# A change to a kernel

A Trainium2 kernel in raw Bass. Each change is traced through the code before it is run; then its result is given, and at the end why.

## The inputs

From the reference program:

~~~python
D_MODEL = 1024
BATCH = 1
SEQ = 256
DEPTH = 2
HEAD_DIM = 64
NA_HEADS = 8
DIFF_HEADS = 4
GQA_Q_HEADS = 8
GQA_KV_HEADS = 2
BRANCH_WIDTH = 512
N_BRANCHES = 3
D_FF = 2816
GRID_W = 64
NA_WIN_ROWS = 8
NA_WIN_COLS = 16
WINDOW = 128
BLOCK = 128
T5_BUCKETS = 32
T5_MAX_DIST = 128
T5_HEADS = DIFF_HEADS + GQA_Q_HEADS
NEG_INF = -1e30
EPS = 1e-6
PROJ_SPLITS = (
    NA_HEADS * HEAD_DIM, NA_HEADS * HEAD_DIM, NA_HEADS * HEAD_DIM,
    DIFF_HEADS * 2 * HEAD_DIM, DIFF_HEADS * 2 * HEAD_DIM, DIFF_HEADS * 2 * HEAD_DIM,
    GQA_Q_HEADS * HEAD_DIM, GQA_KV_HEADS * HEAD_DIM, GQA_KV_HEADS * HEAD_DIM,
)
W_IN_COLS = sum(PROJ_SPLITS)
PROJ_OFFSETS = tuple(sum(PROJ_SPLITS[:i + 1]) for i in range(len(PROJ_SPLITS) - 1))
CHUNK = 64
N_MEM = 256
N_A_LAYERS = DEPTH // 2
N_B_LAYERS = DEPTH - N_A_LAYERS
MAIN_WIDTH = 3 * D_MODEL // 4
MEM_WIDTH = D_MODEL // 4
MIX_WIDTH = MAIN_WIDTH + MEM_WIDTH
HG_HEAD_DIM = 128
HG_HEADS = MAIN_WIDTH // HG_HEAD_DIM
MEM_HEADS = 4
def setup_inputs(seed=0):
    out = dict(first_inputs(seed))
    for name, value in second_inputs(seed + 1).items():
        if name != "x":
            out[name + "_2"] = value
    return out
def setup_inputs(seed=0):
    import zlib
    import numpy as np
    out = dict(_drawn_inputs(seed))
    spreads = {}
    factors = {'b_gate': 8.0,
     'na_rpb': 3.627,
     'diff_subln_g': 3.693,
     'gqa_sink': 8.0,
     'ffn1_norm_2': 4.724,
     'mix_norm_2': 3.891,
     'mem_norm_2': 8.0,
     'mem_q_gain_2': 8.0,
     'mem_k_gain_2': 8.0,
     'hgrn_o_gain_2': 5.566,
     'fox_q_gain_2': 25.037,
     'kv_norm_2': 8.0,
     'fox_f_bias_2': 5.952,
     'fox_k_gain_2': 21.96,
     'ffn2_norm_2': 5.561}
    for name, (base, spread) in spreads.items():
        noise = np.random.default_rng([zlib.crc32(name.encode()), seed]).standard_normal(out[name].shape)
        drawn = base * np.exp(spread * noise) if base else spread * noise
        out[name] = __import__('jax').numpy.asarray(drawn.astype(out[name].dtype))
    for name, factor in factors.items():
        out[name] = (out[name] * factor).astype(out[name].dtype)
    return out
~~~

## The kernel

This version passes the check below. Parts that the changes do not touch are left out, as marked.

~~~python
import math
from contextlib import ExitStack
import numpy as np
import concourse.bass as bass
from concourse import mybir
F32 = mybir.dt.float32
F32R = mybir.dt.float32r
ALU = mybir.AluOpType
ACT = mybir.ActivationFunctionType
AX_X = mybir.AxisListType.X
P = 128
D_MODEL = 1024
SEQ = 256
DEPTH = 2
D_FF = 2816
KT = D_MODEL // P
# ... lines 17 to 27 left out
C_ID, C_BLK, C_PRE, C_ONE, C_NAM, C_SEG, C_LEFT, C_HM, C_CAUS, C_HOT, C_GM, C_END = np.cumsum(
# ... lines 29 to 63 left out
class Place:
    def __init__(self):
# ... lines 66 to 70 left out
        self.h = 0
        self.f = 0
# ... lines 73 to 78 stand in the diff
        self.link = 0
    def use(self, bank):
# ... lines 81 to 91 left out
def mixed_transformer(nc, A, C, out):
    def k_tiles(w):
        return w.rearrange("(k p) n -> p k n", p=P)
    ffn_w = [(A["ffn_w_gate"][l, j], A["ffn_w_up"][l, j], A["ffn_w_down"][l, j])
             for l in range(DEPTH) for j in range(2)]
    ffn_w += [(A[j + "_w_gate_2"][l], A[j + "_w_up_2"][l], A[j + "_w_down_2"][l])
              for l in range(DEPTH) for j in ("ffn1", "ffn2")]
    PLAN = [("start",)]
    for l in range(DEPTH):
# ... lines 101 to 137 left out
        before = [("sums", j - 1, 0)] if j else []
# ... lines 139 to 166 left out
    rpb_tab = nc.dram_tensor("rpb_tab", [DEPTH, 120, P], F32).ap()
    gate_tab = nc.dram_tensor("gate_tab", [12, SEQ], F32).ap()
    with ExitStack() as ctx:
        def sb(name, shape, dt=F32):
            return ctx.enter_context(nc.sbuf_tensor(name, shape, dt))
        def sem(name):
            return ctx.enter_context(nc.semaphore(name))
        ring_base = (nc.sbuf_base + 31) // 32 * 32
        sb("weights", [P, RING * SLOT + 8])
        raw = nc.alloc_sbuf_tensor_at("raw", [P, RING, SLOT], F32, offset=ring_base)
# ... lines 177 to 183 stand in the diff
        accT = sb("accT", [P, 2, 2, SEQ])
        cst = sb("cst", [P, C_SEG])
        rows = sb("rows", [P, 2, P])
        cols = sb("cols", [P, 2, P])
        epsc = sb("epsc", [P, 1])
        memk = sb("memk", [P, DEPTH, 2, SEQ])
        memv = sb("memv", [P, DEPTH, TT, 2 * P])
        negm = sb("negm", [P, 2, 2, TT])
        ssum = sb("ssum", [P, 2, 2, TT])
        esnk = sb("esnk", [P, 2, 2, TT])
        rinv = sb("rinv", [P, 2, 2, TT])
        lamp = sb("lamp", [P, DEPTH, 4, HD])
        lamw = sb("lamw", [P, DEPTH, 8])
        sinkc = sb("sinkc", [P, DEPTH, 8])
        lbc = sb("lbc", [P, 4, 6])
        ARENA = 88 * 1024 + 32
# ... lines 200 to 205 stand in the diff
        sb("arena", [P, ARENA // 4])
        base = (base + 31) // 32 * 32
        def at(name, off, shape, dt=F32):
            n = 4
            for s in shape[1:]:
                n *= s
            assert off + n <= ARENA - 32, (name, off + n)
            return nc.alloc_sbuf_tensor_at(name, shape, dt, offset=base + off)
        K = 1024
        natl = at("natl", 0, [P, 2, TT, D_MODEL])
        hot = at("hot", 16 * K, [P, 1024])
        t5s = at("t5s", 20 * K, [P, 512])
        rpbp = at("rpbp", 22 * K, [P, DEPTH, P])
        hm = at("hm", 24 * K, [P, DEPTH, KT, 2 * SEQ], F32R)
        gmr = at("gmr", 56 * K, [16, P])
# ... lines 221 to 232 stand in the diff
        kdup = at("kdup", 24 * K, [P, 2, SEQ])
        vnat = at("vnat", 26 * K, [P, TT, 9 * P])
# ... lines 235 to 240 left out
        mrg = at("mrg", 59 * K, [P, KT, 2 * SEQ], F32R)
# ... lines 242 to 248 left out
        hqm = at("hqm", 26 * K, [P, 2, SEQ])
# ... lines 250 to 259 left out
        yh = at("yh", 56 * K, [P, KT, 2 * SEQ], F32R)
# ... lines 261 to 268 left out
        fk = at("fk", 46 * K, [P, 6, SEQ])
# ... lines 270 to 273 left out
        hkv = at("hkv", 58 * K, [P, KT, 2 * SEQ], F32R)
        caus = at("caus", 82 * K, [P, TT, SEQ])
        ps = ctx.enter_context(nc.psum_tensor("ps", [P, 8, 512], F32))
        ident, blk, pre, one = (cst[:, c:c + P] for c in (C_ID, C_BLK, C_PRE, C_ONE))
# ... lines 278 to 284 left out
        summed = sem("summed")
        acc_free = sem("acc_free")
# ... lines 287 to 296 left out
        filled = [sem(f"filled{i}") for i in range(8)]
        drained = [sem(f"drained{i}") for i in range(8)]
# ... lines 299 to 304 stand in the diff
        hl_hi, seg_ready = sem("hl_hi"), sem("seg_ready")
        hs_half, hn_rs, hn_mul, hg_mul = sem("hs_half"), sem("hn_rs"), sem("hn_mul"), sem("hg_mul")
# ... lines 307 to 309 left out
        id_in, cst_in, hot_in, hcst_in = sem("id_in"), sem("cst_in"), sem("hot_in"), sem("hcst_in")
# ... lines 311 to 316 left out
        mk_sq, mk_rs = sem("mk_sq"), sem("mk_rs")
# ... lines 318 to 367 left out
        def _(sp):
# ... lines 369 to 380 left out
            for kind, *arg in PLAN:
# ... lines 382 to 392 left out
                else:
                    for s in range(SLOTS[kind]):
                        load(n.g + s, (n.g + s) % RING, slot_sources(kind, arg[0] if arg else 0, s))
                        if kind == "start" and s == 2:
                            sp.dma_start(natl[:, 1], A["x"][0].rearrange("(t p) d -> p t d", p=P)).then_inc(nat_in[1], 16)
                            sp.dma_start(cst[:, C_BLK:C_SEG], C[:, C_BLK:C_SEG]).then_inc(cst_in, 16)
# ... lines 399 to 412 left out
        def _(pool):
# ... lines 414 to 424 left out
            pool.dma_start(lamp[:, :, :, :], bass.AP(lam.tensor, 0, [[0, P], [4 * HD, DEPTH], [HD, 4], [1, HD]])).then_inc(vec_in, 16)
            pool.dma_start(sinkc[:, :, :], bass.AP(A["gqa_sink"].tensor, 0, [[0, P], [8, DEPTH], [1, 8]])).then_inc(vec_in, 16)
            for l in range(DEPTH):
                pool.dma_start(rpbp[0:120, l, 48:79], A["na_rpb"][l].rearrange("h r c -> (h r) c")).then_inc(small_in, 16)
            pool.wait_ge(small_in, 16 * DEPTH)
# ... lines 430 to 479 left out
        def _(pe):
            n = Place()
            mm = nc.tensor.matmul
            def fill(b):
                if n.fill[b]:
                    pe.wait_ge(drained[b], n.fill[b])
                n.use(b)
            stats_due = []
            def statistics():
# ... lines 489 to 492 left out
                if what == "both":
                    mm(ps[:, 4, 0:SEQ], one, sqw[:, 0, :], start=True, stop=True)
                    mm(ps[:, 4, SEQ:], one, sq[:, 0, :], start=True, stop=True).then_inc(filled[4], 1)
# ... lines 496 to 503 left out
            def acc_bank(e):
                if not isinstance(e, int) or e >= 2:
                    pe.wait_ge(summed, e - 1)
# ... lines 507 to 557 left out
            def narrow_duo(g, rhs, waits, first):
# ... lines 559 to 569 left out
                narrow(range(4, KT), g + 1, 1, rhs).then_inc(slot_done, 1)
# ... lines 571 to 582 left out
            def duo(g, e, rhs, waits, first, second=4, order=tuple(range(KT))):
# ... lines 584 to 602 left out
            def turn_rows(src, cols_):
                fill(6)
                for t in range(TT):
                    for i in range(cols_):
# ... lines 607 to 614 stand in the diff
            for kind, *arg in PLAN:
                if kind == "start":
# ... lines 617 to 634 left out
                    for k in range(KT):
# ... lines 636 to 656 left out
                    def token_factors():
                        pe.wait_ge(cols_in, 1)
                        pe.wait_ge(cst_in, 16)
                        pe.wait_ge(diag_ready, 1)
                        fill(3)
                        mm(ps[:, 3, :], one, diag[:, :, :].rearrange("p a n -> p (a n)"), start=True, stop=True).then_inc(filled[3], 1)
                    def later_vectors():
# ... lines 664 to 669 left out
                        mm(ps[0:12, 5, :], relb[:, :], hot[0:32, 0:512], start=True, stop=True).then_inc(filled[5], 1)
# ... lines 671 to 679 left out
                elif kind in ("norm", "normed"):
                    n.h += 1
# ... lines 682 to 693 stand in the diff
                        for t in range(TT):
                            last = nc.tensor.transpose(ps[:, 6, t * P:(t + 1) * P], fz[:, 2, t * P:(t + 1) * P], ident)
# ... lines 696 to 704 left out
                    for s in range(FT // 2):
                        weights(n.g + s)
                        r = (n.g + s) % RING
                        if s == 0:
                            for m in range(2):
                                pe.wait_ge(summed, n.e - 1 + m)
# ... lines 711 to 716 left out
                        elif s == 5:
                            pe.wait_ge(act_lo, FT // 2 * (n.f + 1))
                            for nt in range(0, KT, 2):
# ... lines 720 to 750 left out
                elif kind == "mix":
                    e0 = n.e
                    turned_fill = {}
                    def logits(b):
                        pe.wait_ge(acc_free, e0 + {"na": 4, "diff": 10, "gqa": 15}[BATCHES[b][0][0]])
                        for i in range(2):
                            u = 2 * b + i
                            keys = kdup[:, (u - 8) // 2, :] if u >= 8 else qk[:, u, 1, :]
# ... lines 759 to 791 left out
                    for s in range(27):
                        def between():
                            if s - 1 in V_SLOTS:
                                pe.wait_ge(acc_free, e0 + 15)
# ... lines 796 to 840 left out
                elif kind == "out":
                    rhs, waits = (mrg, mrg, yh, yf)[arg[0]], h_in
                    if arg[0] == 2:
                        def waits(k):
                            if k >= 6:
                                pe.wait_ge(drained[MEM_VALUES], mem_fill[0])
                            else:
# ... lines 848 to 851 left out
                                pe.wait_ge(y_lo, DEPTH + k // 2 + 1)
                    if arg[0] == 3:
                        def tiles(s, ks):
                            for k in ks:
                                if k >= 6:
                                    pe.wait_ge(drained[2], av_fill[k - 6])
                                else:
                                    pe.wait_ge(y_lo, DEPTH + 3 + k + 1)
# ... lines 860 to 883 left out
                    elif arg[0] == 2:
# ... lines 885 to 906 left out
                        pe.wait_ge(summed, n.e)
# ... lines 908 to 916 left out
                elif kind == "hgrn":
                    e0 = n.e
                    turn_fill, cross_fill, sums_fill = {}, {}, {}
                    def head(what, hh, t):
# ... lines 921 to 963 left out
                        elif what == "sums":
                            pe.wait_ge(summed, e0 + 3 * (hh // 2) + 3)
# ... lines 966 to 976 left out
                        else:
# ... lines 978 to 982 left out
                            mm(ps[:, b, :], one, root[:, :, :].rearrange("p a n -> p (a n)"), start=True, stop=True).then_inc(filled[b], 1)
                    q1 = n.q + 1
                    def mem(what, u):
# ... lines 986 to 1007 left out
                        elif what == "values":
# ... lines 1009 to 1012 left out
                            for k in range(2):
                                for c in range(2):
                                    v = k * P + HD * c
                                    for t in range(TT):
                                        last = mm(ps[HD * c:HD * c + HD, MEM_VALUES, k * SEQ:(k + 1) * SEQ], memv[:, 0, t, v:v + HD],
# ... lines 1018 to 1026 left out
                                    if w not in (LAST_NORM, ("sums", HEADS - 1, 0)):
                                        head(*w)
# ... lines 1029 to 1035 stand in the diff
                        else:
                            narrow_slot(n.g + s, n.e + s, s, h, hooks)
# ... lines 1038 to 1041 left out
                elif kind == "kv":
                    e0 = n.e
                    duo(n.g, n.e, hkv, h_in, 6)
# ... lines 1045 to 1051 stand in the diff
                            slot(n.g + s, n.g + s, n.e + s, n.e + s, hkv, nts=(1,) if s == 6 else (0, 1), hooks={3: between})
                    n.g += 7
                    n.e += 7
                elif kind == "fox":
                    q0 = n.q
                    turned_fill, av_fill = {}, {}
                    def scores(u):
# ... lines 1059 to 1062 left out
                        queries, keys = (fqm[:, j, :], memk[:, 1, j, :]) if what == "mem" else (fq[:, j, :], fk[:, j, :])
                        for c in range(2):
                            rows_ = slice(HD * c, HD * c + HD)
                            fill(4 + c)
                            mm(ps[:, 4 + c, 0:SEQ], queries[rows_, P:], keys[rows_, :], start=True, stop=True)
                            m = SEQ if what == "mem" else P
                            mm(ps[:, 4 + c, SEQ:SEQ + m], queries[rows_, 0:P], keys[rows_, 0:m], start=True, stop=True)\
# ... lines 1070 to 1100 left out
                    for s in range(2, 7):
                        i = 2 * (s - 3)
                        def norm_of(s_):
                            if s_ == 2:
                                pe.wait_ge(summed, n.e + 2)
# ... lines 1106 to 1140 left out
        def _(act_e):
# ... lines 1142 to 1157 left out
            def mean_log():
                n.use(4)
                act_e.wait_ge(filled[4], n.fill[4])
                if stats_due and stats_due[0] == "both":
                    fn(rstd[:, 0:SEQ], ps[:, 4, 0:SEQ], ACT.Ln, bias=gain(1, R_EPS), scale=1.0 / D_MODEL)
                    fn(rstdf[:, :], ps[:, 4, SEQ:], ACT.Ln, bias=epsc[:, 0:1], scale=1.0 / D_MODEL).then_inc(drained[4], 1)
                else:
                    m = SEQ + 2 if stats_due and stats_due[0] == "values" else SEQ
                    fn(rstd[:, 0:m], ps[:, 4, 0:m], ACT.Ln, bias=epsc[:, 0:1], scale=1.0 / D_MODEL).then_inc(drained[4], 1)
# ... lines 1167 to 1173 left out
            def norm_pair(j, row, x=None, src=xT, dst=h):
                act_e.wait_ge(x_ready, (n.x if x is None else x) + j + 1)
# ... lines 1176 to 1178 left out
            def squares(j, x=None):
                act_e.wait_ge(x_ready, (n.x if x is None else x) + j + 1)
                fn(sq[:, 2 * j:2 * j + 2, :], xT[:, 2 * j:2 * j + 2, :], ACT.Square).then_inc(sq_ready, 1)
            def copy_out(g, c, e, er, only=None):
# ... lines 1183 to 1186 left out
                if only is not None:
# ... lines 1188 to 1204 left out
                    act_e.wait_ge(drained[b], n.fill[b])
                fn(dst, dst, ACT.Exp, scale=-0.5).then_inc(done, 1)
# ... lines 1207 to 1216 stand in the diff
                n.use(b)
                flat = dst[:, :, :].rearrange("p a n -> p (a n)")
# ... lines 1219 to 1229 left out
            for kind, *arg in PLAN:
                if kind == "start":
                    def token_sums(i, ts=range(TT)):
                        act_e.wait_ge(nat_in[i], 16)
                        for t in ts:
                            fn(junk[:, :], natl[:, i, t, :], ACT.Square, accum_out=ssq[:, 2 * i + t:2 * i + t + 1]).then_inc(ssq_done, 1)
                            act_e.wait_ge(ssq_done, 2 * i + t + 1)
                    def mem_pair(l, j):
# ... lines 1238 to 1240 left out
                        for i in range(2):
                            k = 2 * j + i
                            last = fn(hm[:, l, k, 0:SEQ], ps[:, 4 + j, i * SEQ:(i + 1) * SEQ], ACT.Copy,
                                      scale=gmem[:, KT * l + k:KT * l + k + 1])
# ... lines 1245 to 1267 left out
                    fn(ssq[:, :], ssq[:, :], ACT.Ln, bias=epsc[:, 0:1], scale=1.0 / D_MODEL).then_inc(ssq_done, 1)
# ... lines 1269 to 1273 left out
                    guard[0] = (acc_free, 1)
# ... lines 1275 to 1278 left out
                    guard[0] = (acc_free, 3)
                    split(4, 4)
                    n.use(3)
                    n.use(5)
                    n.use(6)
# ... lines 1284 to 1292 stand in the diff
                    n.x = 4
                elif kind == "stats":
# ... lines 1295 to 1304 left out
                elif kind == "ffn":
# ... lines 1306 to 1312 left out
                    def pair(i, j):
                        g, gr, e, er, c = n.g + 2 * i, n.g + 2 * j, n.e + 2 * i, n.e, n.c
                        act_e.wait_ge(acc_free, e + 1)
# ... lines 1316 to 1332 left out
                    if n.f == 0:
# ... lines 1334 to 1341 left out
                        fn(qm[:, :], qm[:, :], ACT.Exp, scale=-0.5).then_inc(mk_rs, 1)
# ... lines 1343 to 1383 left out
                elif kind == "mix":
# ... lines 1385 to 1415 left out
                    def gate(s):
                        if s >= 15:
                            t = accT[:, (n.c + s) % 2]
                            act_e.wait_ge(acc_free, n.e + s + 1)
# ... lines 1420 to 1425 left out
                    for s in range(27):
# ... lines 1427 to 1442 left out
                        else:
                            if s == 26:
                                Lw = Lmix[:, 0].rearrange("p c a n -> p (c a n)")
                                fn(Lw, sq[:, 4:8, :].rearrange("p a n -> p (a n)"), ACT.Square).then_inc(ho_sq, 1)
# ... lines 1447 to 1502 left out
                elif kind == "hgrn":
                    def head(what, hh, t):
# ... lines 1505 to 1526 left out
                        elif what == "sums":
# ... lines 1528 to 1534 left out
                            fn(root[:, hh % 2, :], ps[:, b, P:3 * P], ACT.Square).then_inc(drained[b], 1)
# ... lines 1536 to 1568 left out
                    for s in range(13):
# ... lines 1570 to 1586 left out
                        if s and part != 1:
                            act_e.wait_ge(summed, n.e + s + 1)
# ... lines 1589 to 1598 left out
                        if s == 1:
# ... lines 1600 to 1602 left out
                            fn(qn[:, :, :].rearrange("p a n -> p (a n)"), ps[:, b, :], ACT.Ln, bias=epsc[:, 0:1],
                               scale=1.0 / HD).then_inc(drained[b], 1)
                            logs()
# ... lines 1606 to 1612 stand in the diff
                    guard[:] = [None, None]
                    n.post += 9
# ... lines 1615 to 1617 left out
                elif kind == "kv":
                    for s in range(7):
# ... lines 1620 to 1625 left out
                            token_out(n.g + s, 2 * ((n.e + s) % 2), fv[:, :, v:v + 2 * P], rstd[:, SEQ:SEQ + 2])
                        else:
# ... lines 1628 to 1638 stand in the diff
                    n.e += 7
                    n.c += 7
                elif kind == "fox":
# ... lines 1642 to 1682 left out
                    for s in range(7):
# ... lines 1684 to 1715 left out
                        if s >= 4:
                            act_e.wait_ge(summed, n.e + s + 1)
# ... lines 1718 to 1730 left out
        def _(dve):
            n = Place()
            v = nc.vector
            def link(ins):
                n.link += 1
                ins.then_inc(dve_link, 1)
                dve.wait_ge(dve_link, n.link)
# ... lines 1738 to 1745 left out
            def add_up(dst, c, e, er, cr=None, scaled=True, root=None):
                dve.wait_ge(acc_copied, c + 1)
                v.tensor_tensor(dst, acc(er), accT[:, (c if cr is None else cr) % 2], ALU.add).then_inc(summed, 1)
                dve.wait_ge(summed, e + 1)
# ... lines 1750 to 1753 left out
                v.tensor_tensor(dst, dst, rstd2 if root is None else root, ALU.mult).then_inc(acc_free, 1)
            def token_taken(c, e):
                dve.wait_ge(acc_copied, c + 1)
                dve.wait_ge(summed, e)
                v.memset(tick[:, 0:1], 0.0).then_inc(summed, 1)
                dve.wait_ge(acc_free, e)
                v.memset(tick[:, 1:2], 0.0).then_inc(acc_free, 1)
            rstd2 = bass.AP(rstd[:, :].tensor, rstd[:, :].offset, [rstd[:, :].ap[0], [0, 2], [1, SEQ]])
            def norm_pair(j, row, src=xT, dst=h):
                dve.wait_ge(h_hi, 4 * n.h + j + 1)
                for k in (2 * j, 2 * j + 1):
                    last = v.scalar_tensor_tensor(dst[:, k, SEQ:], src[:, k, :], gain(0, row + k), dst[:, k, 0:SEQ].bitcast(F32),
                                                  ALU.mult, ALU.subtract)
                last.then_inc(h_lo, 1)
            def sum_squares(j, weighted=False):
                n.squares += 1
                dve.wait_ge(sq_ready, n.squares)
                if weighted:
                    for i in range(2):
# ... lines 1773 to 1775 left out
                        else:
                            ins = v.scalar_tensor_tensor(sqw[:, i, :], sq[:, k, :], gain(1, R_BOTH + k), sqw[:, i, :], ALU.mult, ALU.add)
                    link(ins)
                    if j == 3:
                        v.tensor_tensor(sqw[:, 0, :], sqw[:, 0, :], sqw[:, 1, :], ALU.add)
                if j:
# ... lines 1782 to 1787 stand in the diff
                dve.wait_ge(qn_rs, n.q)
                v.scalar_tensor_tensor(dst, dst, g_col, src[:, :, :], ALU.mult, ALU.mult).then_inc(qn_done, 1)
            def toeplitz(r, a):
                t = biasr[:, r, :]
                return bass.AP(t.tensor, t.offset + 3 * P - 1 - a * P, [t.ap[0], [-1, SEQ]])
            n.bias, n.masked, n.bias_in, n.y_hi, n.squares, n.exps = 0, 0, [0] * 8, 0, 0, 0
            def small_vectors():
                lam4 = lamp[:, :, :, :].rearrange("p l (a b) n -> p l a b n", b=2)
                for l in range(DEPTH):
                    link(v.tensor_tensor(lam4[:, l, :, 0, :], lam4[:, l, :, 0, :], lam4[:, l, :, 1, :], ALU.mult))
                    link(v.tensor_reduce(lamw[:, l, 0:2], lam4[:, l, :, 0, :], AX_X, ALU.add))
                    lam_init = 0.8 - 0.6 * math.exp(-0.3 * l)
                    link(v.tensor_scalar(gain(1, R_SUB + l), gain(1, R_SUB + l), 1.0 - lam_init, None, ALU.mult))
                link(v.tensor_scalar(sinkc[:, :, :], sinkc[:, :, :], -1.0, None, ALU.mult))
                halves = cols[:, 1, R_BG:R_BG + 48]
                link(v.tensor_scalar(halves, halves, 0.5, None, ALU.mult))
                both = cols[:, 1, R_BOTH:R_BOTH + KT]
                g_last = cols[:, 0, R_FINAL:R_FINAL + KT]
                g_ffn = cols[:, 0, R_FFN1:R_FFN1 + KT]
                link(v.tensor_tensor(both, g_last, g_last, ALU.mult))
                link(v.tensor_scalar(both, both, EPS, None, ALU.add))
                link(v.tensor_tensor(g_ffn, g_ffn, g_last, ALU.mult))
                link(v.memset(cols[:, 1, R_EPS:R_EPS + 1], EPS * EPS))
                lb = cols[:, 1, R_LB:R_LB + 6]
                v.tensor_tensor(lbc[:, 0, :], lb, lb, ALU.subtract).then_inc(lb_ready, 1)
                dve.wait_ge(mk_rs, 1)
                for l in range(DEPTH):
                    v.scalar_tensor_tensor(memk[:, l], memk[:, l], gain(1, R_MK + l), qm[:, l], ALU.mult, ALU.mult)
# ... lines 1816 to 1824 left out
            for kind, *arg in PLAN:
                if kind == "start":
# ... lines 1827 to 1860 left out
                    v.tensor_tensor(memk[:, 0], acc(0), accT[:, 0], ALU.add).then_inc(summed, 1)
# ... lines 1862 to 1871 left out
                    dve.wait_ge(summed, 1)
                    v.memset(tick[:, 0:1], 0.0).then_inc(summed, 1)
# ... lines 1874 to 1879 left out
                    rstdm2 = bass.AP(rstdm[:, :].tensor, rstdm[:, :].offset, [rstdm[:, :].ap[0], [0, 2], [1, SEQ]])
                    v.memset(ssum[:, 0, 0, :], 0.0).then_inc(drained[3], 1)
                    dve.wait_ge(summed, 1)
                    v.tensor_tensor(memk[:, 0], memk[:, 0], rstdm2, ALU.mult).then_inc(acc_free, 1)
                    dve.wait_ge(acc_free, 1)
                    v.memset(tick[:, 1:2], 0.0).then_inc(acc_free, 1)
# ... lines 1886 to 1890 left out
                    add_up(memk[:, 1], 2, 2, 2, scaled=False)
                    split(4, 4)
                    v.tensor_tensor(memk[:, 1], memk[:, 1], rstdm2, ALU.mult).then_inc(acc_free, 1)
# ... lines 1894 to 1899 left out
                                           ALU.mult, ALU.add).then_inc(t5_done, 1)
                    v.memset(ssum[:, 0, 1, :], 0.0).then_inc(drained[5], 1)
# ... lines 1902 to 1907 stand in the diff
                    n.x = 4
                elif kind == "stats":
# ... lines 1910 to 1917 left out
                elif kind == "ffn":
# ... lines 1919 to 1922 left out
                    def pair(i, j):
                        g, gr = n.g + 2 * i, n.g + 2 * j
                        add_up(b1, n.c + 2 * i + 1, n.e + 2 * i + 1, n.e + 1, n.c + 1)
                        dve.wait_ge(acc_free, n.e + 2 * i + 2)
# ... lines 1927 to 1931 left out
                        v.tensor_tensor(a_t[:, :, SEQ:], b1, a_t[:, :, 0:SEQ].bitcast(F32), ALU.subtract).then_inc(act_lo, 1)
# ... lines 1933 to 1941 left out
                    if arg[0] == 6:
                        dve.wait_ge(fz_log, 3)
                        v.tensor_tensor_scan(fz[:, 0, :], fz[:, 2, :], fz[:, 1, :], 0.0, ALU.add, ALU.subtract).then_inc(fl_ready, 1)
# ... lines 1945 to 1948 left out
                    def gate_rows(heads):
                        for hh in heads:
                            ins = v.scalar_tensor_tensor(fb[:, 0, hh, :], fb[:, 1, hh, :], fdn[:, 1, hh:hh + 1], caus[:, 0, :],
# ... lines 1952 to 1960 left out
                    for s in range(FT // 2):
# ... lines 1962 to 1980 left out
                        if arg[0] == 4 and 1 <= s <= 4:
                            dve.wait_ge(final_rstd, 1)
                            for k in (2 * s - 2, 2 * s - 1):
                                ins = v.scalar_tensor_tensor(xT[:, k, :], xT[:, k, :], gain(0, R_FINAL + k), rstdf[:, :],
# ... lines 1985 to 2008 left out
                elif kind == "mix":
                    l = arg[0]
                    turned_last = {}
                    def reduce(b):
                        for i in range(2):
                            kind, j, _ = BATCHES[b][i]
                            for c in range(2):
# ... lines 2016 to 2035 left out
                                if kind == "gqa":
# ... lines 2037 to 2040 left out
                                    v.tensor_scalar(esnk[:, i, c, :], m, sink, None, ALU.subtract).then_inc(l_ready, 1)
                    def scale(b):
                        for i in range(2):
# ... lines 2044 to 2055 left out
                            if kind == "diff":
                                link(ins)
                                for a in range(TT):
                                    ins = v.scalar_tensor_tensor(Lmix[:, i, 0, a, :], Lmix[:, i, 1, a, :], r[:, 1, a:a + 1],
# ... lines 2060 to 2067 left out
                    for s in range(27):
# ... lines 2069 to 2096 left out
                        elif s == 14:
# ... lines 2098 to 2104 left out
                            v.tensor_tensor(sq[:, 0, :], ps[:, b + 1, 0:SEQ], accT[:, c % 2, 1, :], ALU.add).then_inc(summed, 1)
                            dve.wait_ge(summed, e + 1)
                            v.tensor_tensor(kdup[:, :, :], kdup[:, :, :], rstd2, ALU.mult)
                            v.tensor_tensor(sq[:, 0, :], sq[:, 0, :], rstd[:, 0:SEQ], ALU.mult).then_inc(acc_free, 1)
                        else:
                            if s == 26:
                                dve.wait_ge(ho_sq, 2 * l + 2)
                                v.tensor_tensor(sub_lo[:, :], Lmix[:, 0].rearrange("p c a n -> p (c a n)"), sub_hi[:, :].bitcast(F32),
                                                ALU.subtract).then_inc(ho_lo, 1)
# ... lines 2114 to 2119 left out
                elif kind == "branch":
                    Lw = Lmix[:, 0].rearrange("p c a n -> p (c a n)")
                    d4 = sq[:, 4:8, :].rearrange("p a n -> p (a n)")
                    for s in range(6):
# ... lines 2124 to 2141 left out
                        v.scalar_tensor_tensor(gt, gt, 1.0, ps[:, b:b + 2, :].rearrange("p b (a n) -> p (b a) n", a=2),
                                               ALU.add, ALU.mult).then_inc(summed, 1)
                        dve.wait_ge(acc_free, n.e + s)
                        v.memset(ssum[:, 0, 0, :], 0.0).then_inc(acc_free, 1)
                        if s >= 2:
                            dve.wait_ge(summed, n.e + s + 1)
# ... lines 2148 to 2150 left out
                            else:
                                for m in (0, 2):
                                    v.tensor_tensor(gt[:, m:m + 2], g0_[:, m:m + 2], gt[:, m:m + 2], ALU.add).then_inc(merged, 1)
                                for m in (0, 2):
                                    dve.wait_ge(h_hi, 4 * n.h + 2 * (s - 4) + m // 2 + 1)
                                    hi = mrg[:, j + m:j + m + 2, 0:SEQ].bitcast(F32)
                                    v.scalar_tensor_tensor(mrg[:, j + m:j + m + 2, SEQ:], gt[:, m:m + 2], 0.5, hi,
                                                           ALU.mult, ALU.subtract).then_inc(h_lo, 1)
# ... lines 2159 to 2161 left out
                elif kind == "out":
# ... lines 2163 to 2171 left out
                    def residual(s):
# ... lines 2173 to 2180 left out
                        dve.wait_ge(summed, e)
                        v.memset(ssum[:, 0, 0, :], 0.0).then_inc(summed, 1)
                        dve.wait_ge(acc_free, e)
                        v.memset(ssum[:, 0, 1, :], 0.0).then_inc(acc_free, 1)
# ... lines 2185 to 2190 left out
                    for s in range(4):
                        e = n.e + s
                        x2 = xT[:, 2 * s:2 * s + 2, :]
                        if arg[0] == 3:
# ... lines 2195 to 2197 left out
                            if s:
                                dve.wait_ge(summed, e)
                            v.memset(ssum[:, 0, 0, :], 0.0).then_inc(summed, 1)
# ... lines 2201 to 2208 left out
                    if arg[0] == 3:
                        dve.wait_ge(summed, n.e + 4)
                        v.memset(ssum[:, 0, 0, :], 0.0).then_inc(acc_free, 11)
# ... lines 2212 to 2214 left out
                elif kind == "hgrn":
                    def head(what, hh, t):
# ... lines 2217 to 2222 left out
                        elif what == "decay":
# ... lines 2224 to 2229 left out
                            for lv in range(4 * t, 4 * t + 4):
# ... lines 2231 to 2236 left out
                                ins = v.tensor_tensor(d, d, kq, ALU.mult)
# ... lines 2238 to 2272 left out
                    def mem(what, u):
# ... lines 2274 to 2296 left out
                        elif what == "values":
# ... lines 2298 to 2301 left out
                            v.tensor_tensor(yb[:, :, SEQ:], ps[:, MEM_VALUES, :].rearrange("p (a n) -> p a n", a=2),
                                            yb[:, :, 0:SEQ].bitcast(F32), ALU.subtract).then_inc(drained[MEM_VALUES], 1)
# ... lines 2304 to 2329 left out
                    for s in range(13):
# ... lines 2331 to 2346 left out
                        dst = hqm[:, :, :] if s == 0 else t
# ... lines 2348 to 2354 left out
                        if s and part == 1:
# ... lines 2356 to 2358 left out
                            last.then_inc(summed, 1)
                        elif part >= 2 and s:
# ... lines 2361 to 2366 stand in the diff
                            y_lower(1)
                        if s == 2 or s >= 6:
                            split_at(s, 3)
                        if part == 2 and s:
                            dve.wait_ge(z_post, n.post)
                            q_ = hq[:, 2 * hp:2 * hp + 2, :]
                            link(v.scalar_tensor_tensor(q_, q_, 1.0, t, ALU.add, ALU.mult))
# ... lines 2374 to 2377 left out
                        if s and part == 0:
                            dve.wait_ge(z_post, n.post)
                            for i in range(2):
                                hh = 2 * hp + i
                                link(v.tensor_scalar(t[:, i, :], t[:, i, :], lbc[:, 3, hh:hh + 1], lbc[:, 2, hh:hh + 1],
# ... lines 2383 to 2385 left out
                        if s == 1:
                            qk_norm(hqm[:, :, :], gain(1, R_MQ))
# ... lines 2388 to 2397 left out
                    v.memset(ssum[:, 0, 0, :], 0.0).then_inc(acc_free, 13)
# ... lines 2399 to 2401 left out
                    n.e += 13
                    n.u += 2
# ... lines 2404 to 2409 stand in the diff
                        if s < 3:
                            add_up(fk[:, 2 * s:2 * s + 2, :], c, e, e)
                        elif s < 6:
                            token_taken(c, e)
                        else:
                            dve.wait_ge(acc_copied, c + 1)
                            v.tensor_tensor(fz[:, 0, :], ps[:, 2 * (e % 2) + 1, 0:SEQ], accT[:, c % 2, 1, :], ALU.add).then_inc(summed, 1)
                            dve.wait_ge(summed, e + 1)
                            v.tensor_tensor(fz[:, 0, :], fz[:, 0, :], rstd[:, 0:SEQ], ALU.mult).then_inc(acc_free, 1)
                            dve.wait_ge(acc_free, e + 1)
                            v.tensor_scalar(fz[:, 0, :], fz[:, 0, :], gain(1, R_FB), None, ALU.add).then_inc(fz_ready, 1)
                            dve.wait_ge(fz_ready, 1)
# ... lines 2422 to 2427 stand in the diff
                elif kind == "fox":
                    p0 = n.post
                    turned_fill = {}
                    def logits(u):
# ... lines 2432 to 2434 left out
                        for c in range(2):
# ... lines 2436 to 2441 left out
                            if what == "mem":
                                m = negm[:, u % 2, c, :]
                                link(v.tensor_reduce(m, ps[:, b, :].rearrange("p (a n) -> p a n", a=TT), AX_X, ALU.max, negate=True))
# ... lines 2445 to 2502 left out
                    for s in range(7):
# ... lines 2504 to 2519 left out
                        v.tensor_tensor(dst, src, rstd2, ALU.mult).then_inc(summed, 1)
# ... lines 2521 to 2552 left out
~~~

## The check

Each version is built for the chip and then run in the instruction-level simulator with its race detector on. The run must end, and the outputs must be finite and agree with the reference within bounds. A version can fail by a data race, a semaphore race, a deadlock, NaN or inf, wrong values, a read of memory that it has not written, or a refusal by the build. The simulator fills memory that was never written with NaN and refuses most reads of bytes that still belong to an earlier tile. The race detector takes semaphore waits and drains, with what follows from them, as order. Queue order serves between TensorE's matmuls and transposes, except in the row-tile case below; on another engine it does not order a compute instruction's write after an earlier compute instruction's read, whatever the distance. It also counts as data races, when nothing orders them, two engines on one PSUM bank and 32-partition quadrant, reads included; two matmuls from different row tiles of one tiling mode into one bank and quadrant; and two Pool instructions in which different Q7 cores both read or both write the same 16 partitions, the cores being counted from each operand's start partition. A wait on an engine's compute instruction covers its earlier compute instructions. Most reads of SBUF or PSUM bytes last written under another tensor's name are refused, padding included.

## Change 1, to the kernel above

~~~diff
--- before.py
+++ after.py
@@ -73,6 +73,7 @@
         self.s = 0
         self.u = 0
         self.q = 0
+        self.low = 0
         self.post = 0
         self.fill = [0] * 8
         self.o = 0
@@ -177,7 +178,10 @@
         wlo = nc.alloc_sbuf_tensor_at("wlo", [P, RING, SLOT], F32R, offset=ring_base)
         whi = sb("whi", [P, RING, SLOT], F32R)
         xT = sb("xT", [P, KT, SEQ])
-        sq = sb("sq", [P, KT, SEQ])
+        sq_base = (nc.sbuf_base + 31) // 32 * 32
+        sb("squares", [P, KT * SEQ + 8])
+        sq = nc.alloc_sbuf_tensor_at("sq", [P, KT, SEQ], F32, offset=sq_base)
+        sq_r = nc.alloc_sbuf_tensor_at("sq_r", [P, KT, SEQ], F32R, offset=sq_base)
         h = sb("h", [P, KT, 2 * SEQ], F32R)
         rstd = sb("rstd", [P, SEQ + 2])
         tick = sb("tick", [P, 2])
@@ -200,6 +204,7 @@
         qn_base = (nc.sbuf_base + 31) // 32 * 32
         sb("pair", [P, 2 * SEQ + 8])
         qn = nc.alloc_sbuf_tensor_at("qn", [P, 2, SEQ], F32, offset=qn_base)
+        qn_r = nc.alloc_sbuf_tensor_at("qn_r", [P, 2, SEQ], F32R, offset=qn_base)
         hll = nc.alloc_sbuf_tensor_at("hll", [P, 2, TT, P], F32R, offset=qn_base)
         relb = sb("relb", [32, 12])
         base = nc.sbuf_base
@@ -221,12 +226,15 @@
         gmem = at("gmem", 57 * K, [P, 16])
         qm = at("qm", 64 * K, [P, DEPTH, 2, SEQ])
         junk = at("junk", 68 * K, [P, D_MODEL])
+        qm_r = at("qm_r", 64 * K, [P, DEPTH, 2, SEQ], F32R)
+        junk_r = at("junk_r", 68 * K, [P, D_MODEL], F32R)
         diag = at("diag", 72 * K, [P, 4, P])
         rstdm = at("rstdm", 74 * K, [P, SEQ])
         ssq = at("ssq", 87 * K, [P, 4])
         sqw = at("sqw", 56 * K, [P, 2, SEQ])
         rstdf = at("rstdf", 58 * K, [P, SEQ])
         onat = at("onat", 0, [P, TT, D_MODEL])
+        blk_r = at("blk_r", 87 * K + 512, [P, P], F32R)
         act = at("act", 0, [P, FT, 2 * SEQ], F32R)
         qk = at("qk", 0, [P, 12, 2, SEQ])
         ymix = at("ymix", 0, [P, 12, 2 * SEQ], F32R)
@@ -299,6 +307,7 @@
         l_ready, p_exp, p_ready = sem("l_ready"), sem("p_exp"), sem("p_ready")
         y_hi, y_lo, mix_lo = sem("y_hi"), sem("y_lo"), sem("mix_lo")
         qn_sq, qn_rs, qn_done = sem("qn_sq"), sem("qn_rs"), sem("qn_done")
+        qn_low, mk_low = sem("qn_low"), sem("mk_low")
         f_gate, lf_done = sem("f_gate"), sem("lf_done")
         hx_ready, hs_ready = sem("hx_ready"), sem("hs_ready")
         ho_sq, ho_lo, ho_rs, ho_n = sem("ho_sq"), sem("ho_lo"), sem("ho_rs"), sem("ho_n")
@@ -607,8 +616,17 @@
                         last = nc.tensor.transpose(ps[:, 6, (t * cols_ + i) * P:(t * cols_ + i + 1) * P],
                                                    src[:, i, t * P:(t + 1) * P], ident)
                 last.then_inc(filled[6], 1)
-            def qk_norm(src=qn, b=7):
+            def two_parts(b, high, low):
+                fill(b)
+                mm(ps[:, b, :], blk_r[:, :], high, start=True, stop=False)
+                mm(ps[:, b, :], blk_r[:, :], low, start=False, stop=True).then_inc(filled[b], 1)
+            def qk_norm(src=qn, b=7, low=None):
                 n.q += 1
+                if low is not None:
+                    n.low += 1
+                    pe.wait_ge(qn_low, n.low)
+                    two_parts(b, src[:, :, :].rearrange("p a n -> p (a n)"), low.rearrange("p a n -> p (a n)"))
+                    return
                 pe.wait_ge(qn_sq, n.q)
                 fill(b)
                 mm(ps[:, b, :], blk, src[:, :, :].rearrange("p a n -> p (a n)"), start=True, stop=True).then_inc(filled[b], 1)
@@ -682,12 +700,14 @@
                 elif kind == "ffn":
                     duo(n.g, n.e, h, h_in, 6)
                     if n.f == 0:
-                        pe.wait_ge(mk_sq, 1)
+                        pe.wait_ge(mk_low, 1)
                         for l, b in enumerate((7, 5)):
                             fill(b)
-                            mm(ps[:, b, :], blk, qm[:, l].rearrange("p a n -> p (a n)"), start=True, stop=True).then_inc(filled[b], 1)
+                            mm(ps[:, b, :], blk_r[:, :], qm_r[:, l].rearrange("p a n -> p (a n)"), start=True, stop=False)
+                            mm(ps[:, b, :], blk_r[:, :], junk_r[:, 512 * l:512 * l + 512], start=False, stop=True)\
+                                .then_inc(filled[b], 1)
                     if arg[0] == 6:
-                        qk_norm(b=5)
+                        qk_norm(qn_r, 5, low=sq_r[:, 2:4, :])
                     def gate_totals():
                         pe.wait_ge(fl_ready, 2)
                         fill(6)
@@ -1029,7 +1049,7 @@
                     narrow_duo(n.g, h, h_in, 6)
                     for s in range(2, 13):
                         if s == 2:
-                            qk_norm()
+                            qk_norm(qn_r, low=sq_r[:, 4:6, :])
                         hooks = {2 * p + 1: (lambda p=p: turn_at(s, p)) for p in range(3)}
                         if s in (2, 5, 8):
                             token_slot(n.g + s, n.e + s, s % 2, h, hooks)
@@ -1045,7 +1065,7 @@
                     for s in range(2, 7):
                         def between():
                             if s in (3, 5):
-                                qk_norm(qn if s == 3 else sq[:, 6:8, :])
+                                qk_norm(qn_r if s == 3 else sq_r[:, 6:8, :], low=sq_r[:, 2:4, :] if s == 3 else sq_r[:, 4:6, :])
                         if 3 <= s < 6:
                             token_slot(n.g + s, n.e + s, 2 * ((n.e + s) % 2), hkv, {3: between})
                         else:
@@ -1207,10 +1227,12 @@
             def qk_norm(src, ready):
                 qk_squares(src, ready)
                 qk_roots()
-            def qk_squares(src, ready, dst=qn, free=0):
+            def qk_squares(src, ready, dst=qn, free=0, full=None):
                 act_e.wait_ge(*ready)
                 if n.q - free:
                     act_e.wait_ge(qn_done, n.q - free)
+                if full is not None:
+                    fn(full, src, ACT.Square)
                 fn(dst[:, :, :], src, ACT.Square).then_inc(qn_sq, 1)
                 n.q += 1
             def qk_roots(dst=qn, b=7):
@@ -1284,9 +1306,10 @@
                     split(5, 5)
                     token_out(3, 2, memv[:, 1], ssq)
                     guard[1] = (acc_free, 4)
-                    fn(qm[:, 0], memk[:, 0], ACT.Square)
                     act_e.wait_ge(acc_free, 3)
-                    fn(qm[:, 1], memk[:, 1], ACT.Square).then_inc(mk_sq, 1)
+                    keys = memk[:, :, :, :].rearrange("p l a n -> p (l a n)")
+                    fn(junk[:, :], keys, ACT.Square)
+                    fn(qm_r[:, :, :, :].rearrange("p l a n -> p (l a n)"), keys, ACT.Square).then_inc(mk_sq, 1)
                     n.h = 3
                     n.n = 1
                     n.g = n.e = n.c = 4
@@ -1606,7 +1629,7 @@
                             act_e.wait_ge(drained[b], n.fill[b])
                             fn(qn[:, :, :], qn[:, :, :], ACT.Exp, scale=-0.5).then_inc(qn_rs, 1)
                         if s == 0:
-                            qk_squares(hqm[:, :, :], (summed, n.e + 1))
+                            qk_squares(hqm[:, :, :], (summed, n.e + 1), qn_r)
                         elif s < 12:
                             split(n.g + s + 3, n.g + s + 3)
                     y_upper(2)
@@ -1628,11 +1651,11 @@
                             copy_out(n.g + s, n.c + s, n.e + s, n.e + s, only=1 if s == 6 else None)
                         guard[(n.c + s) % 2] = (acc_free, n.e + s + 1)
                         if s == 1:
-                            qk_squares(fk[:, 0:2, :], (acc_free, n.e + 1))
+                            qk_squares(fk[:, 0:2, :], (acc_free, n.e + 1), qn_r, full=sq[:, 2:4, :])
                         elif s == 2:
-                            qk_squares(fk[:, 2:4, :], (acc_free, n.e + 2), sq[:, 6:8, :], 1)
+                            qk_squares(fk[:, 2:4, :], (acc_free, n.e + 2), sq_r[:, 6:8, :], 1, full=sq[:, 4:6, :])
                         elif s == 5:
-                            qk_squares(fk[:, 4:6, :], (acc_free, n.e + 3), free=1)
+                            qk_squares(fk[:, 4:6, :], (acc_free, n.e + 3), qn_r, 1, full=sq[:, 2:4, :])
                         if s >= 3:
                             norm_pair(s - 3, arg[0], n.x - 4)
                     n.g += 7
@@ -1782,6 +1805,9 @@
                     link(v.tensor_tensor(sq[:, 0:2, :], sq[:, 0:2, :], sq[:, 2 * j:2 * j + 2, :], ALU.add))
                 if j == 3:
                     v.tensor_tensor(sq[:, 0, :], sq[:, 0, :], sq[:, 1, :], ALU.add).then_inc(sum_done, 1)
+            def low_part(low, full, high, squares):
+                dve.wait_ge(qn_sq, squares)
+                v.tensor_tensor(low, full, high, ALU.subtract).then_inc(qn_low, 1)
             def qk_norm(dst, g_col, src=qn, b=7):
                 n.q += 1
                 n.use(b)
@@ -1902,6 +1928,11 @@
                     dve.wait_ge(drained[6], 1)
                     split(5, 5)
                     token_taken(3, 3)
+                    dve.wait_ge(cst_in, 16)
+                    v.tensor_copy(blk_r[:, :], blk)
+                    dve.wait_ge(mk_sq, 1)
+                    v.tensor_tensor(junk_r[:, :], junk[:, :], qm[:, :, :, :].rearrange("p l a n -> p (l a n)"), ALU.subtract)\
+                        .then_inc(mk_low, 1)
                     n.use(7)
                     n.use(5)
                     n.g = n.e = n.c = 4
@@ -2361,6 +2392,11 @@
                             v.scalar_tensor_tensor(dst, src, 0.5, rstd2, ALU.mult, ALU.mult).then_inc(summed, 1)
                         else:
                             v.tensor_tensor(dst, src, rstd2, ALU.mult).then_inc(summed, 1)
+                        if s == 0:
+                            v.tensor_copy(blk_r[:, :], blk)
+                            dve.wait_ge(summed, n.e + 1)
+                            link(v.tensor_tensor(sq[:, 4:6, :], hqm[:, :, :], hqm[:, :, :], ALU.mult))
+                            low_part(sq_r[:, 4:6, :], sq[:, 4:6, :], qn[:, :, :], n.q + 1)
                         if s and part != 1:
                             n.post += 1
                         if s == 12:
@@ -2404,6 +2440,12 @@
                 elif kind == "kv":
                     for s in range(7):
                         split(n.g + s + AHEAD, n.g + s + AHEAD)
+                        if s == 0:
+                            v.tensor_copy(blk_r[:, :], blk)
+                        if s == 2:
+                            low_part(sq_r[:, 2:4, :], sq[:, 2:4, :], qn[:, :, :], n.q + 1)
+                        if s == 3:
+                            low_part(sq_r[:, 4:6, :], sq[:, 4:6, :], sq[:, 6:8, :], n.q + 2)
                         if s == 4:
                             qk_norm(fk[:, 0:2, :], gain(1, R_FK))
                         c, e = n.c + s, n.e + s
@@ -2422,6 +2464,8 @@
                             link(v.tensor_scalar(fz[:, 2, :], fz[:, 0, :], 0.0, None, ALU.min))
                         if s >= 3:
                             norm_pair(s - 3, arg[0])
+                        if s == 5:
+                            low_part(sq_r[:, 2:4, :], sq[:, 2:4, :], qn[:, :, :], n.q + 2)
                     n.g += 7
                     n.e += 7
                     n.c += 7
~~~

### Trace

1. The hunks in diff order.
 - `Place`: adds counter `n.low`.
 - Allocation: `sq` becomes a placed F32 tensor at `sq_base`, with `sq_r` (F32R) at the same offset; `qn_r` aliases `qn`.
 - Arena: `qm_r` aliases `qm` at 64K, `junk_r` aliases `junk` at 68K, `blk_r` is new at 87K+512.
 - Semaphores: `qn_low`, `mk_low`.
 - PE: `two_parts` and `qk_norm(low=...)`, two accumulating F32R matmuls into bank 7 or 5; the first ffn waits on `mk_low` and uses `qm_r`, `junk_r`; the ffn with arg 6, hgrn and kv pass `low`.
 - Activation: `qk_squares` gains `full`; start writes `junk` and `qm_r`; hgrn and kv write `qn_r`, `sq_r[:, 6:8]`, `sq[:, 2:4]` and `sq[:, 4:6]`.
 - Vector: `low_part`; start writes `blk_r` and `junk_r`; hgrn and kv rewrite `blk_r` and form the low parts.

2. Space. `blk_r` takes 128 × 4 = 512 bytes per partition, from 87K+512 to 88K. The assertion allows `off + n <= ARENA - 32`, and ARENA is 88·1024+32, so the limit is exactly 88K and it holds. `ssq` takes 16 bytes at 87K, clear of `blk_r`. `junk_r` is 4K, from 68K to 72K, and `diag` starts at 72K. `qm_r` is 2·2·256·4 = 4K, from 64K to 68K. `squares` adds 32 bytes plus rounding over the old `sq`; the growth is small.

3. Matmul operands and banks. In `two_parts` the stationary operand is `blk_r`, F32R, and both moving operands are F32R with 512 columns, which is one 2 KiB bank. The first has `start=True`, the second `start=False, stop=True`. The Trainium skill's page "PSUM — Partial Sum Buffer" says that the first clears the written bits and the second then adds. `fill(b)` stands before the pair and the `filled[b]` increment is on the second. Both use all rows, so no row tiles differ. The arithmetic is high plus (full minus high), which restores the square. This closes.

4. Counts in start. Activation writes `junk` from `keys`, then `qm_r` with `.then_inc(mk_sq, 1)`. It waits `acc_free` 3 first, and the second memory-key product comes from the vector queue's multiply into `memk[:, 1]`. Vector does `dve.wait_ge(mk_sq, 1)`, subtracts into `junk_r`, and increments `mk_low`. PE does `pe.wait_ge(mk_low, 1)` in the first ffn. Does anything wait in a ring? Activation needs `acc_free` 3, which `token_taken(3, 3)` also waits for before this point, and its later increment is issued before the `mk_sq` wait. No ring.

5. Who wrote what vector reads in start, and under which name? The writer of the high part is `fn(qm_r[:, :, :, :].rearrange("p l a n -> p (l a n)"), keys, ACT.Square).then_inc(mk_sq, 1)`. It covers all 4K at arena offset 64K under the name `qm_r`. The next reader is `v.tensor_tensor(junk_r[:, :], junk[:, :], qm[:, :, :, :].rearrange(...), ALU.subtract)`. Its third operand is `qm`, a separate tensor allocated at the same offset. The two old writes to `qm[:, 0]` and `qm[:, 1]` are removed by this same change. Vector waits `mk_sq` 1, so the read certainly follows the write through `qm_r`. Can a later write under `qm` come between? The exponent into `qm` depends on the PE result, which needs `mk_low`, the increment of this very read. So at the read every byte was last written under `qm_r`. The check refuses most reads of bytes last written under another tensor's name.

6. Is an alias perhaps the same name? `at("qm", ...)` and `at("qm_r", ...)` make two names through `alloc_sbuf_tensor_at`. Elsewhere the high part of an F32R tensor is read through its own tensor: `a_t[:, :, 0:SEQ].bitcast(F32)`, `sub_hi[:, :].bitcast(F32)`, `dst[:, k, 0:SEQ].bitcast(F32)`. The new subtraction has no such form. The other operand, `junk`, is written by `fn(junk[:, :], keys, ACT.Square)` and read as `junk`; `junk_r` is written and read by PE as `junk_r`. Those two are consistent. Only `qm` is not.

7. hgrn, s = 0. Activation writes `qn_r` by `qk_squares(hqm[:, :, :], (summed, n.e + 1), qn_r)`. Vector's `low_part(sq_r[:, 4:6, :], sq[:, 4:6, :], qn[:, :, :], n.q + 1)` waits `qn_sq` and reads `qn`. This is the same fault with another pair. The full part is written by vector itself under `sq`, with `link` before the read, so that operand closes. The root stage writes `qn` only after `filled[7]`, which follows `qn_low`, so no write races the subtraction.

8. kv counts, with q0 as the start value of `n.q`.
 - s = 2: vector waits `qn_sq` q0+1, posted by activation at its s = 1, which needs `acc_free` n.e+1 from vector's s = 0.
 - s = 3: waits q0+2, posted at activation's s = 2 after `acc_free` n.e+2, from vector's s = 1.
 - s = 4: `qk_norm` raises `n.q` to q0+1.
 - s = 5: `n.q + 2` is q0+3, posted at activation's s = 5, which needs `qn_done` for the first norm, given at vector's s = 4.
 PE takes low 1 at s = 3, low 2 at s = 5 and low 3 in the ffn with arg 6, matching vector's order. No deadlock.

9. kv reuse of `sq[:, 2:4]`. Activation rewrites it at s = 5 after waiting `qn_done` for the first norm. That norm needed bank 7 filled, so PE had finished reading `sq_r[:, 2:4]`. Ordered. The high operands at s = 2, 3 and 5 are again read as `qn`, `sq[:, 6:8, :]` and `qn` after writes through `qn_r`, `sq_r[:, 6:8, :]` and `qn_r`: three more reads under the wrong name.

10. `blk_r` rewrites. It is written in start after `cst_in` 16, and `mk_low` on a later vector instruction covers it. In hgrn and kv it is rewritten before `low_part`, whose `qn_low` PE waits on. What else uses the last 512 bytes of the arena lies in lines left out; this is not needed for the finding.

11. Weighing. Space, matmul forms, counts and the printed orders close. The reads of `qm` after `qm_r` in start, then of `qn` and `sq[:, 6:8]` in hgrn and kv, do not. The start one is met first and on every schedule, because semaphores force the write before the read. The forecast is a refused read of bytes that belong to another tensor's name.

Verdict before the run: it reads memory that it has not written, or goes out of bounds (chance of passing: 6 in 100).

### Result

The version read memory that it had not written, or went out of bounds.

~~~text
RuntimeError: Attempt to read data for sbuf tensor qm_63 (id: 45) accessed memory that's potentially conflicting with
  - qm_r_65 (line 218, 
~~~

## Trying a fix

Step 5 found this fault: `qm_63` is the subtraction's third operand, and `qm_r_65` is Activation's output name; 45 is the id of `qm_63`, and the text stops after `(line 218`. Step 9 lists the same slip in kv, step 7 in hgrn. Each read needs the writer's tensor, bitcast to F32.

~~~diff
--- before.py
+++ after.py
@@ -1932,5 +1932,5 @@
                     v.tensor_copy(blk_r[:, :], blk)
                     dve.wait_ge(mk_sq, 1)
-                    v.tensor_tensor(junk_r[:, :], junk[:, :], qm[:, :, :, :].rearrange("p l a n -> p (l a n)"), ALU.subtract)\
+                    v.tensor_tensor(junk_r[:, :], junk[:, :], qm_r[:, :, :, :].rearrange("p l a n -> p (l a n)").bitcast(F32), ALU.subtract)\
                         .then_inc(mk_low, 1)
                     n.use(7)
@@ -2397,5 +2397,5 @@
                             dve.wait_ge(summed, n.e + 1)
                             link(v.tensor_tensor(sq[:, 4:6, :], hqm[:, :, :], hqm[:, :, :], ALU.mult))
-                            low_part(sq_r[:, 4:6, :], sq[:, 4:6, :], qn[:, :, :], n.q + 1)
+                            low_part(sq_r[:, 4:6, :], sq[:, 4:6, :], qn_r[:, :, :].bitcast(F32), n.q + 1)
                         if s and part != 1:
                             n.post += 1
@@ -2444,7 +2444,7 @@
                             v.tensor_copy(blk_r[:, :], blk)
                         if s == 2:
-                            low_part(sq_r[:, 2:4, :], sq[:, 2:4, :], qn[:, :, :], n.q + 1)
+                            low_part(sq_r[:, 2:4, :], sq[:, 2:4, :], qn_r[:, :, :].bitcast(F32), n.q + 1)
                         if s == 3:
-                            low_part(sq_r[:, 4:6, :], sq[:, 4:6, :], sq[:, 6:8, :], n.q + 2)
+                            low_part(sq_r[:, 4:6, :], sq[:, 4:6, :], sq_r[:, 6:8, :].bitcast(F32), n.q + 2)
                         if s == 4:
                             qk_norm(fk[:, 0:2, :], gain(1, R_FK))
@@ -2466,5 +2466,5 @@
                             norm_pair(s - 3, arg[0])
                         if s == 5:
-                            low_part(sq_r[:, 2:4, :], sq[:, 2:4, :], qn[:, :, :], n.q + 2)
+                            low_part(sq_r[:, 2:4, :], sq[:, 2:4, :], qn_r[:, :, :].bitcast(F32), n.q + 2)
                     n.g += 7
                     n.e += 7
~~~

All five subtractions now read the high part under the name that Activation wrote, with the same bytes, dtype and waits, so no count or space total changes. The root stages still write and read `qn` and `qm` under one name. What remains is a second fault behind the first: another tensor over `blk_r` or `sq` in left-out lines, or an unordered rewrite there. The printed orders close, so passing is more likely than not. Chance of passing: 72 in 100.

The patched version passed the check.

The run confirms that the five renamed reads, together, let the kernel pass; it tested none of them alone, and the patched version was not run on a chip. The patch only quiets the check: addresses, bytes and waits are as before, and nothing of the change is given up. The forecast's words on the root stages rest partly on left-out lines, since the first write into `qm` there is not printed.

## Why change 1 failed

The rule is the check's own: most reads of bytes last written under another tensor's name are refused. Before the change activation wrote `qm[:, 0]` and `qm[:, 1]` and the matmul read `qm[:, l]`, one name throughout.

Only the checker objects. The address, the bytes and the 4-byte size are the same under both names, and the wait on `mk_sq` already puts the write before the read.

The trace in hindsight. Step 5 decided it, and steps 7 and 9 found the four later reads with the same fault. The first run stopped before those, so their refusal is likely but was not shown. The patched version has none of the five.

Step 4 judged the absence of a ring with some lines left out, and step 10 left open who else uses the arena's last 512 bytes. The later pass settles for the simulator that neither stops the run.

To carry over. When a change adds a second placed tensor over the same bytes and moves a writer to it, check that each reader before the next write uses that name, with `.bitcast` where it needs the other dtype.
